# Two transformer blocks with gated feed-forward, attention, convolution, retention and cross-attention

A Trainium2 kernel in Tile, and a series of changes to it. Each change is traced through the code, then its result is given.

`_plan` cuts all weights into chunks of at most `CH` = 2048 columns, and `_Weights` streams them from DRAM into `raw` tiles with three slots. ScalarE copies each slice of a chunk into an F32R tile `hi`, VectorE writes the remainder `raw - hi` into `lo`, and `get` hands both parts of a block to TensorE. `mm3` adds three products per block in PSUM: high by high, high by low and low by high. `_Core.step` and `run` interleave these slices with the work that empties PSUM banks, taken from five `ps` and three `po` slots. The framework derives the waits between engines from the tile accesses and gives each tag its slots in the order of first writes.

## The inputs

The reference program's inputs, by name, type and shape:

~~~text
x: float32 [1, 256, 1024]
meta_tokens: float32 [16, 1024]
rel_bias_table: float32 [32, 8]
ffn1_norm: float32 [1, 1024]
ffn1_w_in: float32 [1, 1024, 5632]
ffn1_w_out: float32 [1, 2816, 1024]
mix_norm: float32 [1, 1024]
w_in: float32 [1, 1024, 4360]
forget_bias: float32 [1, 8]
fox_q_norm: float32 [1, 64]
fox_k_norm: float32 [1, 64]
swa_q_norm: float32 [1, 64]
swa_k_norm: float32 [1, 64]
swa_sinks: float32 [1, 8]
w_branch_fox: float32 [1, 512, 1024]
w_branch_swa: float32 [1, 512, 1024]
w_out: float32 [1, 1024, 1024]
ffn2_norm: float32 [1, 1024]
ffn2_w_in: float32 [1, 1024, 5632]
ffn2_w_out: float32 [1, 2816, 1024]
mem_2: float32 [1, 256, 1024]
positions_2: int32 [1, 256]
norm_mix_w_2: float32 [1024]
w_in_2: float32 [1024, 2560]
conv_w_2: float32 [31, 512]
conv_b_2: float32 [512]
conv_ln_w_2: float32 [512]
conv_ln_b_2: float32 [512]
ret_gn_w_2: float32 [512]
w_out_2: float32 [1024, 1024]
norm_xattn_w_2: float32 [1024]
norm_mem_w_2: float32 [1024]
xq_w_2: float32 [1024, 1024]
xkv_w_2: float32 [1024, 2048]
xo_w_2: float32 [1024, 1024]
norm_mlp_w_2: float32 [1024]
mlp_up_w_2: float32 [1024, 4096]
mlp_down_w_2: float32 [4096, 1024]
norm_f_w_2: float32 [1024]
~~~

## The kernel

This version passes the check below. Parts that the changes do not touch are left out, as marked.

~~~python
import math
from contextlib import ExitStack
import numpy as np
import concourse.bass as bass
import concourse.tile as tile
from concourse import mybir
from concourse._compat import with_exitstack
F32 = mybir.dt.float32
F32R = mybir.dt.float32r
I32 = mybir.dt.int32
AF = mybir.ActivationFunctionType
ALU = mybir.AluOpType
AX = mybir.AxisListType
P = 128
D = 1024
KD = D // P
SEQ = 256
NMETA = 16
T1 = SEQ + NMETA
TP = 288
XP = 320
LINE = 64
SHIFT, SHIFT1 = 13, 16
WITH_META = ("f1g", "d1", "ka", "fa", "va")
DFF = 2816
MF = DFF // P
DFF2 = 4096
MF2 = DFF2 // P
H = 8
EPS = 1e-6
BIG = 1e30
CH = 2048
LOOK = 4096
LN_EXP = "natural_log_exp_and_others"
SILU = "silu_and_others"
_RATE = (3, 3, 3, 4, 4.8)
def _plan():
    chunks = []
    def tiles(tag, name, m, ks, col, n=P):
        return [((tag, m, k), name, k, col, n) for k in ks]
    def pairs(tag, name, ms, per=2, base=0):
        ms = list(ms)
        for i in range(0, len(ms), per):
            blocks = []
            for m in ms[i : i + per]:
                blocks += tiles(tag, name, m, range(KD), base + m * P)
            chunks.append(blocks)
    def glu(tag, name, ms, off_g, off_u):
        for m in ms:
            blocks = []
            for k in range(KD):
                blocks.append(((tag + "g", m, k), name, k, off_g + m * P, P))
                blocks.append(((tag + "u", m, k), name, k, off_u + m * P, P))
            chunks.append(blocks)
    def down(tag, name, kt, per):
        for m in range(KD):
            for k0 in range(0, kt, per):
                chunks.append(tiles(tag, name, m, range(k0, min(k0 + per, kt)), m * P))
# ... lines 59 to 72 left out
    for i in range(1, KD, 2):
        blocks = []
        for m in range(i, min(i + 2, KD)):
            blocks += tiles("bf", "w_branch_fox", m, range(4), m * P)
            blocks += tiles("bs", "w_branch_swa", m, range(4), m * P)
        chunks.append(blocks)
    pairs("wo", "w_out", range(KD))
    glu("f2", "ffn2_w_in", range(MF), 0, DFF)
# ... lines 81 to 84 left out
    for k0 in (0, 4):
        chunks.append([(("rv", 0, k), "w_in_2", k, 1536, 512) for k in range(k0, k0 + 4)])
    pairs("rg", "w_in_2", range(4), base=2048)
    pairs("xk", "xkv_w_2", range(KD))
    for half in range(2):
        for k0 in (0, 4):
            chunks.append([(("xv", half, k), "xkv_w_2", k, 1024 + half * 512, 512) for k in range(k0, k0 + 4)])
    for ks in (range(4, KD), range(4)):
        for m0 in (0, 4):
            blocks = []
            for m in range(m0, m0 + 4):
                blocks += tiles("w2", "w_out_2", m, ks, m * P)
            chunks.append(blocks)
    pairs("xq", "xq_w_2", range(KD))
    pairs("xo", "xo_w_2", range(KD))
    pairs("up", "mlp_up_w_2", range(MF2))
    down("dn", "mlp_down_w_2", MF2, 16)
    at, where, start = 0, {}, []
    for c, blocks in enumerate(chunks):
        off = 0
        for key, _, _, _, n in blocks:
            where[key] = (c, off, n)
            off += n
        assert off <= CH
        start.append((at, off))
        at += off
    ends = []
    for c, blocks in enumerate(chunks):
        last = blocks[-1][0][:2]
        more = c + 1 < len(chunks) and chunks[c + 1][0][0][:2] == last
        e = c + 1 if more else c
        ends.append(start[e][0] + start[e][1])
    return chunks, where, start, ends, at
_CST0 = {"ones": (0, P), "eps": (P, 1), "one": (P + 1, 1), "invf": (P + 2, 1)}
_CST0_N = P + 3
_CST = {}
_CST_N = 0
# ... lines 122 to 124 left out
_CST_P = -(-_CST_N // 64) * 64
_OH_N = 384 + 272
def _bucket(d):
    n = np.maximum(d, 0)
    nf = np.maximum(n, 1).astype(np.float32)
    large = 16 + (np.log(nf / np.float32(16)) / np.float32(math.log(8.0)) * np.float32(16)).astype(np.int32)
    return np.where(n < 16, n, np.minimum(large, 31))
def _constants():
# ... lines 133 to 139 left out
    def put(name, a):
        o, w = _CST[name]
        c[: a.shape[0], o : o + w] = a
# ... lines 143 to 148 left out
    for p in range(P):
        if p % 32 < 16:
            sw[p + 16, p] = -1.0
        else:
            sw[p - 16, p] = 1.0
    put("swap", sw)
# ... lines 155 to 169 left out
    for jt, cols in ((0, np.arange(256)), (1, np.arange(128, 256))):
        jj, ii = (jt * P + np.arange(P))[:, None], cols[None]
        same, later = ii // 64 == jj // 64, ii // 64 > jj // 64
        for h in range(H):
            v = np.where(same, np.exp(lg[h] * np.abs(ii - jj)), np.where(later, np.exp(lg[h] * (ii - jj)), 0.0))
            dec[:, h, (0 if jt == 0 else 256) : (256 if jt == 0 else 384)] = v * 32.0 ** -0.5
    return {"c0": c0, "cst": c, "oh": oh, "ohm": mask, "dec": dec}
_PAR = {}
_PAR_N = 0
# ... lines 179 to 183 left out
def _pack(inp):
    f = np.float32
    a = {k: np.asarray(v) for k, v in inp.items()}
    w = {k: (v[0] if v.ndim == 3 else v) for k, v in a.items()}
    perm = np.concatenate([np.arange(64) + 64 * h for t in range(4) for h in (t, t + 4)])
    wi = w["w_in"]
# ... lines 190 to 194 left out
    w["w_branch_swa"] = w["w_branch_swa"][perm]
    chunks, _, _, _, total = _plan()
    flat = np.empty(total * P, f)
    at = 0
    for blocks in chunks:
        n = sum(b[4] for b in blocks)
        dst = flat[at * P : (at + n) * P].reshape(P, n)
        o = 0
        for _, name, k, col, bn in blocks:
            dst[:, o : o + bn] = w[name][k * P : (k + 1) * P, col : col + bn]
            o += bn
        at += n
    def feat(m):
        return np.ascontiguousarray(m.T.reshape(KD, P, -1).transpose(1, 0, 2))
    x, meta = a["x"][0], a["meta_tokens"]
    par = np.zeros((P, _PAR_N), f)
    def put(name, v):
        o, n = _PAR[name]
        par[: v.shape[0], o : o + n] = v
    for name, key in (("g_mix", "mix_norm"), ("g_f2", "ffn2_norm"), ("g_mix2", "norm_mix_w_2"),
                      ("g_xa", "norm_xattn_w_2"), ("g_mem", "norm_mem_w_2"), ("g_mlp", "norm_mlp_w_2"), ("g_f", "norm_f_w_2")):
        put(name, a[key].reshape(KD, P).T)
    for name, key in (("fq", "fox_q_norm"), ("fk", "fox_k_norm"), ("sq", "swa_q_norm"), ("sk", "swa_k_norm")):
        put(name, np.concatenate([a[key][0], a[key][0]])[:, None])
    put("fb", a["forget_bias"].reshape(H, 1))
    put("sink", np.broadcast_to(a["swa_sinks"].reshape(1, H), (P, H)))
    put("tab", a["rel_bias_table"])
    put("cw", a["conv_w_2"].reshape(31, 4, P).transpose(2, 1, 0).reshape(P, 124))
    for name, key in (("cb", "conv_b_2"), ("lw", "conv_ln_w_2"), ("lb", "conv_ln_b_2"), ("gn", "ret_gn_w_2")):
        put(name, a[key].reshape(4, P).T)
    out = {
        "ws": flat,
        "xt": feat(np.concatenate([x, meta, a["ffn1_norm"]])),
        "mt": feat(a["mem_2"][0]),
        "par": par,
        "pos": np.ascontiguousarray(np.broadcast_to(a["positions_2"].reshape(1, SEQ), (P, SEQ))),
    }
    out.update(_constants())
    return out
class _Weights:
    def __init__(self, nc, pool, ws):
        self.nc, self.pool, self.ws = nc, pool, ws
        chunks, self.where, self.start, self.ends, self.total = _plan()
        self.shift = [SHIFT1 if blocks[0][0][0] in WITH_META else SHIFT for blocks in chunks]
        self.raw, self.hi, self.lo = {}, {}, {}
        self.loaded = 0
        self.c, self.o = 0, 0
        self.begun = []
        self.done = 0
        self.used = 0
        self.free = 0
        self.beside = None
    def load(self, cuts=None, before=None):
        c = self.loaded
        if c >= len(self.start):
            return
        at, n = self.start[c]
        t = self.pool.tile([P, CH], F32, tag="raw", bufs=3, name=f"raw{c}")
        src = self.ws[at * P : (at + n) * P].rearrange("(p n) -> p n", n=n)
        cuts = cuts or [0, n]
        for i, (a, b) in enumerate(zip(cuts, cuts[1:])):
            if before:
                before(i)
            self.nc.sync.dma_start(t[:, a:b], src[:, a:b])
        self.raw[c] = t
        self.loaded += 1
    def _part(self, tag, c):
        t = self.pool.tile([P, CH + LINE], F32R, tag=tag, bufs=3, name=f"{tag}{c}")
        return t[:, self.shift[c] : self.shift[c] + CH]
    def _high(self, n):
        c, a = self.c, self.o
        at, size = self.start[c]
        if a == 0:
            self.hi[c] = self._part("hi", c)
            self.lo[c] = self._part("lo", c)
        b = min(a + n, size)
        self.nc.scalar.activation(self.hi[c][:, a:b], self.raw[c][:, a:b], AF.Copy)
        self.begun.append((c, a, b))
        self.c, self.o = (c + 1, 0) if b == size else (c, b)
    def piece(self, to, n=1024):
        if to is None or self.done >= to or self.done >= self.total:
            return False
        while sum(self.start[self.free]) <= self.used:
            self.free += 1
        while len(self.begun) < 2 and self.c < min(len(self.start), self.free + 3):
            self._high(n)
        c, a, b = self.begun.pop(0)
        if self.beside:
            self.beside((b - a) / 1024)
        self.nc.vector.tensor_tensor(self.lo[c][:, a:b], self.raw[c][:, a:b], self.hi[c][:, a:b].bitcast(F32),
                                     op=ALU.subtract)
        self.done = self.start[c][0] + b
        if b == self.start[c][1]:
            self.load()
        return True
    def split(self, to, n=1024):
        while self.piece(to, n):
            pass
    def span(self, key, to):
        c, off, _ = self.where[to]
        end = self.ends[c]
        c, off, _ = self.where[key]
        after = c
        while after + 1 < len(self.start) and self.start[after][0] < end:
            after += 1
        return end, max(self.start[c][0] + off + LOOK, self.ends[after])
    def get(self, key):
        c, off, n = self.where[key]
        self.used = max(self.used, self.start[c][0] + off + n)
        return self.hi[c][:, off : off + n], self.lo[c][:, off : off + n]
LATER = object()
class _Core:
    def __init__(self, nc, W):
        self.nc, self.W = nc, W
        self.pending, self.background = [], []
        self.table = None
    def run(self, work, to, n=1024):
        for g in work:
            if not hasattr(g, "__next__"):
                g = g()
                if not hasattr(g, "__next__"):
                    self.W.piece(to, n)
                    continue
            for said in g:
                if said is LATER:
                    self.pending.append(g)
                    break
                self.W.piece(to, n)
    def drain(self):
        while self.pending:
            work, self.pending = self.pending, []
            self.run(work, None)
    def back(self, n, to=None):
        for _ in range(min(n, len(self.background))):
            self.run([self.background.pop(0)], to)
    def step(self, key, mm, evac=(), hook=None, bg=1, last=False, to=None,
             ahead=True):
        W = self.W
# ... lines 333 to 338 left out
        work, self.pending = self.pending, []
        near = (min(to, W.done + 1024) if last else to) if ahead else None
        self.run(work, near)
        self.pending = list(evac) + self.pending
# ... lines 343 to 348 left out
    def use(self, which):
        if self.table != which:
            self.nc.scalar.preload_act_table_set(which)
            self.table = which
@with_exitstack
def _program(ctx, tc, I, out, probe=None):
    nc = tc.nc
    V, S, T = nc.vector, nc.scalar, nc.tensor
    probe = probe or (lambda name, ap: None)
    ctx.enter_context(tc.manual_schedule())
    base = ctx.enter_context(tc.tile_pool(name="base", bufs=1))
    wpool = ctx.enter_context(tc.tile_pool(name="wpool", bufs=3))
    psum = ctx.enter_context(tc.tile_pool(name="psum", bufs=5, space=bass.MemoryType.PSUM))
    psum_o = ctx.enter_context(tc.tile_pool(name="psum_o", bufs=3, space=bass.MemoryType.PSUM))
    scratch = ctx.enter_context(tc.tile_pool(name="scratch", bufs=1, space=bass.MemoryType.DRAM))
    uid = [0]
    def name(s):
        uid[0] += 1
        return f"{s}_{uid[0]}"
    spare, turn = [True], [0]
    def bank():
        turn[0] = (turn[0] + 1) % 8
        if spare[0] and turn[0] >= 5:
            return bank_o()
        return psum.tile([P, 512], F32, tag="ps", bufs=5, name=name("ps"))
    def bank_o():
        return psum_o.tile([P, 512], F32, tag="po", bufs=3, name=name("po"))
    def tmp(pool, tag, n=TP, bufs=2, dt=F32):
        t = pool.tile([P, -(-n // LINE) * LINE if pool is base else n], dt, tag=tag, bufs=bufs, name=name(tag))
        return t[:, :n]
    W = _Weights(nc, wpool, I["ws"])
    core = _Core(nc, W)
    use, step, background = core.use, core.step, core.background
    par = base.tile([P, 256], F32, name="par")[:, :_PAR_N]
    c0 = base.tile([P, 192], F32, name="c0")[:, :_CST0_N]
    cst = base.tile([P, _CST_P], F32, name="cst")[:, :_CST_N]
    hA = base.tile([P, KD, TP], F32, tag="hA", name="hA")
    hB = base.tile([P, KD, SEQ], F32, name="hB")
    XH = base.tile([P, KD, XP], F32R, name="XH")
    XL = base.tile([P, KD, XP], F32R, name="XL")
    BM = base.tile([P, 2368], F32, tag="BM", name="BM")[:, : H * 290].rearrange("p (h n) -> p h n", h=H)
    cosr = base.tile([P, SEQ], F32, name="cosr")
    sinr = base.tile([P, SEQ], F32, name="sinr")
    def load_x(a, b):
        nc.sync.dma_start(hA[:, a:b, : T1 + 1], I["xt"][:, a:b])
    cuts = (0, 1, 2, 4, 6, 8)
    W.load([256 * c for c in cuts], lambda i: load_x(cuts[i], cuts[i + 1]))
    W.load([0, CH // 2, CH])
    nc.sync.dma_start(c0, I["c0"])
    nc.sync.dma_start(par, I["par"])
    def prm(n, j=0, w=1):
        o, _ = _PAR[n]
        return par[:, o + j : o + j + w]
    def k0(n):
        o, w = _CST0[n]
        return c0[:, o : o + w]
    def kc(n):
        o, w = _CST[n]
        return cst[:, o : o + w]
    def c2(ap):
        return ap.rearrange("p (s c) -> p s c", c=P)
    def backwards(ap):
        return ap[:, :, ::-1]
    def wide(t):
        return t.rearrange("p a b -> p (a b)")
    def mm3(o, w, x, start, stop):
        T.matmul(o, w[0], x[0], start=start, stop=False)
        T.matmul(o, w[0], x[1], start=False, stop=False)
        T.matmul(o, w[1], x[0], start=False, stop=stop)
    def high(h_, src, gain=None):
        if gain is None:
            S.activation(h_, src, AF.Copy)
        else:
            S.activation(h_, src, AF.Copy, scale=gain)
    def low(l_, src, h_, gain=None):
        if gain is None:
            V.tensor_tensor(l_, src, h_.bitcast(F32), op=ALU.subtract)
        else:
            V.scalar_tensor_tensor(l_, src, gain, h_.bitcast(F32), op0=ALU.mult, op1=ALU.subtract)
    def squares(acc, src, m, n):
        if m == 0:
            S.activation(acc, src, AF.Square)
            return lambda: None
        sq = tmp(base, "sq")[:, :n]
        S.activation(sq, src, AF.Square)
        return lambda: V.tensor_tensor(acc, acc, sq, op=ALU.add)
    def finish(hm, m, n, gain, acc, hold=None):
        g = prm(gain, m)
        high(XH[:, m, :n], hm, g)
        if hold is None:
            add = squares(acc[:, :n], hm, m, n)
        yield True
        low(XL[:, m, :n], hm, XH[:, m, :n], g)
        if hold is None:
            add()
        else:
            hold.append(lambda: squares(acc[:, :n], hm, m, n)())
    def rsqrt(dst, src):
        use(LN_EXP)
        S.activation(dst, src, AF.Ln, bias=k0("eps")[: dst.shape[0]])
        S.activation(dst, dst, AF.Exp, scale=-0.5)
    def rms(acc, n):
        ps = bank()
        T.matmul(ps[:, :n], k0("ones"), acc, start=True, stop=True)
        r = tmp(base, "r")
        rsqrt(r[:, :n], ps[:, :n])
        return r
    def xs(k, n=SEQ):
        return XH[:, k, :n], XL[:, k, :n]
    def next_acc():
        return tmp(base, "acc")
    def products(tag, ms, x, evac, ks=range(KD), late=2, out=None, between=(), **kw):
        ks = list(ks)
        ps = {m: bank() for m in ms}
        out = out or (lambda t: t[:, :SEQ])
        def mm():
            cut = len(ks) - (late if len(ms) > 1 else 0)
            for part in (ks[:cut], ks[cut:]):
                for i, m in enumerate(ms):
                    for k in part:
                        mm3(out(ps[m]), W.get((tag, m, k)), x(k), k == ks[0], k == ks[-1])
                    if part and part[0] == ks[0] and i < len(between):
                        between[i]()
        step((tag, ms[0], ks[0]), mm, [lambda m=m: evac(m, ps[m]) for m in ms], to=(tag, ms[-1], ks[-1]), **kw)
    def ffn(f, d, n, h, gain, acc_in, acc_out, bg, together):
        with tc.tile_pool(name="ffn" + f, bufs=2, reuse_waits="tile") as pool:
            AH = pool.tile([P, MF, -(-n // LINE) * LINE], F32R, bufs=1, name="AH" + f)[:, :, :n]
            AL = pool.tile([P, MF, -(-n // LINE) * LINE], F32R, bufs=1, name="AL" + f)[:, :, :n]
            r = []
            stat_at = 0 if together else 1
            def stats():
                r.append(rms(acc_in[:, :n], n))
            def up(ms):
                gu = {m: (bank(), bank()) for m in ms}
                def mm():
                    cut = KD - 1 if len(ms) > 1 else KD
                    for part in (range(cut), range(cut, KD)):
                        for m in ms:
# ... lines 487 to 489 left out
                def evac(m):
                    g, u = gu[m]
                    while not r:
                        yield LATER
                    gr, s, a = tmp(pool, "gr")[:, :n], tmp(pool, "s")[:, :n], tmp(pool, "a")[:, :n]
# ... lines 495 to 498 left out
                    V.tensor_tensor(a, u[:, :n], s, op=ALU.mult)
                    high(AH[:, m], a)
                    yield
                    low(AL[:, m], a, AH[:, m])
                step((f + "g", ms[0], 0), mm, [lambda m=m: evac(m) for m in ms], hook=stats if ms[0] == stat_at else None,
                     bg=bg, last=ms[-1] == MF - 1, to=(f + "g", ms[-1], 0))
            def down(m, ps):
                t = tmp(pool, "t")[:, :n]
                V.scalar_tensor_tensor(t, ps[:, :n], 0.5, r[0][:, :n], op0=ALU.mult, op1=ALU.mult)
                V.tensor_tensor(h[:, m, :n], h[:, m, :n], t, op=ALU.add)
                yield from finish(h[:, m, :n], m, n, gain, acc_out)
            use(LN_EXP)
            if together:
                up((0, 1))
            for m in range(2 if together else 0, MF):
                up((m,))
            for m in range(KD):
                products(d, (m,), lambda k: (AH[:, k], AL[:, k]), down, ks=range(MF), out=lambda t: t[:, :n],
                         bg=bg, last=m == KD - 1)
    def attention_head(pool, st, h, s_of, mask_of, cut):
        def scores():
            ps = bank()
            at, parts = 0, []
            for qt in range(2):
                lhs, rhs = s_of(h, qt)
                n = rhs.shape[-1]
                T.matmul(ps[:, at : at + n], lhs, rhs, start=True, stop=True)
                parts.append(ps[:, at : at + n])
                at += n
            st["s", h] = parts
        def softmax():
            st["p", h] = []
            use(LN_EXP)
            both = []
            for qt, s in enumerate(st.pop(("s", h))):
                p = tmp(pool, "p", 276, bufs=4)[:, : s.shape[-1]]
                mn, sm = tmp(pool, "mn", 1, bufs=4), tmp(pool, "sm", 1, bufs=4)
# ... lines 536 to 540 left out
            for qt, p, sm in both:
                V.reciprocal(sm, sm)
                V.tensor_scalar(p[:, :P], p[:, :P], sm, None, op0=ALU.mult)
                if qt:
                    V.tensor_scalar(p[:, cut : cut + P], p[:, cut : cut + P], sm, None, op0=ALU.mult)
                S.activation(st["pm"][qt][:, h * NMETA : (h + 1) * NMETA], p[:, P : P + NMETA], AF.Copy, scale=sm)
                st["p", h].append(p)
        def rows():
            p0, p1 = st.pop(("p", h))
            ps = bank()
            T.transpose(ps[:, 0:P], p0[:, :P], kc("id"))
            T.transpose(ps[:, P : 2 * P], p1[:, :P], kc("id"))
            T.transpose(ps[:, 2 * P : 3 * P], p1[:, cut : cut + P], kc("id"))
            st["t", h] = ps
        def copy():
            pt = tmp(pool, "pt", 3 * P, bufs=2)
            S.activation(pt, st.pop(("t", h))[:, : 3 * P], AF.Copy)
            st["pt", h] = pt
        def values():
            pt = st.pop(("pt", h))
            t, e = h % 4, h // 4
            o = st["o"][t // 2][64 * e : 64 * e + 64, (t % 2) * SEQ : (t % 2 + 1) * SEQ]
            T.matmul(o, st["v"](h, 0), pt[:, :SEQ], start=t % 2 == 0, stop=False)
            T.matmul(o[:, P:], st["v"](h, 1), pt[:, SEQ:], start=False, stop=False)
        return scores, softmax, rows, copy, values
    def attention_end(pool, st, OH, OL):
        ps = bank()
        for qt in range(2):
            T.transpose(ps[:, qt * P : (qt + 1) * P], st["pm"][qt], kc("id"))
        pt = tmp(pool, "pmt", SEQ, bufs=2)
        S.activation(pt, ps[:, :SEQ], AF.Copy)
        yield LATER
        for t in range(4):
            T.matmul(st["o"][t // 2][:, (t % 2) * SEQ : (t % 2 + 1) * SEQ], st["vm"][:, t], pt,
                     start=False, stop=t % 2 == 1)
        for i in range(2):
            high(wide(OH[:, 2 * i : 2 * i + 2]), st["o"][i])
        yield
        for i in range(2):
            low(wide(OL[:, 2 * i : 2 * i + 2]), st["o"][i], wide(OH[:, 2 * i : 2 * i + 2]))
    def mixer(acc_in, acc_out):
        with tc.tile_pool(name="mixer", bufs=1, reuse_waits="tile") as pool:
            kz = pool.tile([P, H, T1], F32, tag="kz", name="kz")
            qz = pool.tile([P, H, SEQ], F32, tag="qz", name="qz")
            OFH = pool.tile([P, 4, SEQ], F32R, name="OFH")
            OFL = pool.tile([P, 4, SEQ], F32R, name="OFL")
            ks = pool.tile([P, 2, T1 + 1], F32, name="ks")
            qs = pool.tile([P, 4, SEQ], F32, name="qs")
            vf = pool.tile([P, 2, 512], F32, name="vf")
            vfm = pool.tile([P, 4, P], F32, name="vfm")
            vs = pool.tile([P, 2, P], F32, name="vs")
            vsm = pool.tile([P, 4, P], F32, name="vsm")
            gates = (hB, pool.tile([P, KD, SEQ], F32, name="gb"))
            pmf = [pool.tile([P, P], F32, tag="pm", bufs=4, name=f"pmf{i}") for i in range(2)]
            pms = [pool.tile([P, P], F32, tag="pm", bufs=4, name=f"pms{i}") for i in range(2)]
            gq = pool.tile([P, 2], F32, name="gq")
# ... lines 597 to 609 left out
            def project(tag, ms, evac, n=SEQ, width=P, **kw):
                products(tag, ms, lambda k: xs(k, n), evac, late=1, out=lambda t: t[:width, :n], **kw)
# ... lines 612 to 616 left out
                def root():
                    rc = tmp(pool, "rc")[:, :n]
                    rsqrt(rc, ss[:, :n])
                    return rc
                return root
            def forget(m, ps):
# ... lines 623 to 630 left out
                a, b = lf
                V.scalar_tensor_tensor(a[:, 272:], f[:, :SEQ], 0.0, g[:, :SEQ], op0=ALU.min, op1=ALU.subtract)
                V.scalar_tensor_tensor(a[:, 256:272], f[:, SEQ:], 0.0, g[:, SEQ:], op0=ALU.min, op1=ALU.subtract)
                s = 1
                while s < T1:
                    V.tensor_tensor(b[:, 256:], a[:, 256:], a[:, 256 - s : 256 + T1 - s], op=ALU.add)
                    a, b = b, a
# ... lines 638 to 655 left out
            def factor(dst, ps, turned):
                order = backwards if turned else lambda ap: ap
                V.tensor_tensor(dst, order(c2(ps[:, :SEQ])), order(c2(r[0][:, :SEQ])), op=ALU.mult)
            def query_like(ps, write, turned=False):
# ... lines 660 to 666 left out
            def key(m, ps):
                def write(e, q, x, rc):
                    for a, b, o in ((0, P, 0), (P, SEQ, 144), (SEQ, T1, P)):
                        V.scalar_tensor_tensor(kz[q, m + 4 * e, o : o + b - a], x[q, a:b], prm("fk")[q], rc[q, a:b],
                                               op0=ALU.mult, op1=ALU.mult)
                return key_like(ps, write)
            def query(m, ps):
                def write(x, rc):
                    for e in range(2):
                        q = slice(64 * e, 64 * e + 64)
                        V.scalar_tensor_tensor(qz[q, m + 4 * e], x[q], gq[q, 0:1], rc[q], op0=ALU.mult, op1=ALU.mult)
                return query_like(ps, write)
            def key_s(m, ps):
                def write(e, q, x, rc):
                    for a, b, o in ((0, P, 0), (P, SEQ, 145), (SEQ, T1, P)):
                        V.scalar_tensor_tensor(ks[q, e, o : o + b - a], x[q, a:b], prm("sk")[q], rc[q, a:b],
                                               op0=ALU.mult, op1=ALU.mult)
                return key_like(ps, write)
            def query_s(m, ps):
                def write(x, rc):
                    V.scalar_tensor_tensor(qs[:, m], x, gq[:, 1:2], rc, op0=ALU.mult, op1=ALU.mult)
                return query_like(ps, write, True)
            def value(ps, dst, meta):
# ... lines 690 to 699 left out
                yield LATER
                S.activation(dst, c2(vt[:, :SEQ]), AF.Copy)
                meta(vt[:, 2 * P : 3 * P])
            vmask = kc("vmask").rearrange("p (t f) -> p t f", f=P)
            def value_f(m, ps):
                return value(ps, vf[:, :, m * P : (m + 1) * P],
                             lambda vm: V.tensor_tensor(vfm[:, m], vm, vmask[:, m], op=ALU.mult))
            def value_s(m, ps):
                return value(ps, vs, lambda vm: V.tensor_tensor(vsm, vm.unsqueeze(1).broadcast_to((P, 4, P)), vmask,
                                                                op=ALU.mult))
            def gate(i):
                def evac(m, ps):
                    factor(c2(gates[i][:, m]), ps, i == 1)
                return evac
# ... lines 714 to 719 left out
            for m in range(4):
                project("va", (m,), value_f, T1)
            fill = [("kb", 0, key_s, T1)] + [("qb", m, query_s, SEQ) for m in range(4)] + [("vb", 0, value_s, T1)]
            fill += [("ga", m, gate(0), SEQ) for m in range(8)] + [("gb", m, gate(1), SEQ) for m in range(8)]
            def filler():
                tag, m, evac, n = fill.pop(0)
                project(tag, (m,), evac, n)
            filler()
            filler()
            spare[0] = False
            fox = {"pm": pmf, "vm": vfm, "o": [bank_o(), bank_o()],
# ... lines 731 to 734 left out
            for h in range(H):
                heads.append(attention_head(
                    pool, fox, h, lambda h, qt: (qz[:, h, qt * P : (qt + 1) * P], kz[:, h, : (T1 if qt else 144)]),
                    lambda h, qt: fmask[:, :T1] if qt else fmask[:, 144:288], 144))
            for h in range(H):
                heads.append(attention_head(
                    pool, swa, h,
                    lambda h, qt: (qs[:, h % 4, qt * P : (qt + 1) * P], ks[:, h // 4, : (T1 + 1 if qt else 145)]),
                    lambda h, qt: BM[:, h, :273] if qt else BM[:, h, 145:290], 145))
            total, done = len(fill), 0
            for i in range(18):
                if i < 16:
                    heads[i][0]()
                while fill and done < (i + 1) * total / 18:
                    filler()
                    done += 1
                if i < 16:
                    core.run([heads[i][1]], None)
                if 1 <= i <= 16:
                    heads[i - 1][2]()
                    heads[i - 1][3]()
                if i >= 2:
                    heads[i - 2][4]()
                if i == 9:
                    core.run([attention_end(pool, fox, OFH, OFL)], None)
                    swa["o"] = [bank_o(), bank_o()]
            OS = pool.tile([P, 8, SEQ], F32R, tag="kz", name="OS")
            OSH, OSL = OS[:, :4], OS[:, 4:]
            core.run([attention_end(pool, swa, OSH, OSL)], None)
            core.drain()
            spare[0] = True
            YH = base.tile([P, KD, SEQ], F32R, tag="BM", name="YH")
            YL = pool.tile([P, KD, SEQ], F32R, tag="qz", name="YL")
            def branch(m):
                ps = bank()
                def mm():
                    for k in range(4):
                        mm3(ps[:, :SEQ], W.get(("bf", m, k)), (OFH[:, k], OFL[:, k]), k == 0, k == 3)
                    for k in range(4):
                        mm3(ps[:, SEQ:], W.get(("bs", m, k)), (OSH[:, k], OSL[:, k]), k == 0, k == 3)
                def evac():
                    use(SILU)
                    y = tmp(pool, "y", 256 + T1)
                    for i in range(2):
                        S.activation(gates[i][:, m], gates[i][:, m], AF.Tanh, scale=0.5)
                    for i in range(2):
                        V.scalar_tensor_tensor(y[:, i * SEQ : (i + 1) * SEQ], gates[i][:, m], 1.0,
                                               ps[:, i * SEQ : (i + 1) * SEQ], op0=ALU.add, op1=ALU.mult)
                    V.tensor_tensor(c2(y[:, :SEQ]), c2(y[:, :SEQ]), backwards(c2(y[:, SEQ : 2 * SEQ])), op=ALU.add)
                    high(YH[:, m], y[:, :SEQ])
                    yield
                    low(YL[:, m], y[:, :SEQ], YH[:, m])
                step(("bf", m, 0), mm, [evac], last=m == KD - 1)
            for m in range(KD):
                branch(m)
            def merge(m, ps):
                V.scalar_tensor_tensor(hB[:, m], ps[:, :SEQ], 0.5, hA[:, m, :SEQ], op0=ALU.mult, op1=ALU.add)
                yield from finish(hB[:, m], m, SEQ, "g_f2", acc_out)
            for m in ((0, 1, 2), (3,), (4,), (5,), (6,), (7,)):
                products("wo", m, lambda k: (YH[:, k], YL[:, k]), merge, last=m[-1] == KD - 1)
    def memory(pool, MH, ML, accm):
        raw = pool.tile([P, KD, SEQ], F32, name="memraw")
        def one(k):
            high(MH[:, k], raw[:, k], prm("g_mem", k))
            add = squares(accm, raw[:, k], k, SEQ)
            yield
            low(ML[:, k], raw[:, k], MH[:, k], prm("g_mem", k))
            add()
        background.append(lambda: nc.sync.dma_start(raw, I["mt"]))
        background.extend([lambda: None] * 3)
        background.extend([lambda k=k: one(k) for k in range(KD)])
# ... lines 806 to 817 left out
    def mixer2(acc_in, acc_out, MH, ML, accm, kx, vx, rm, held):
        with tc.tile_pool(name="mixer2", bufs=1, reuse_waits="tile") as pool:
            dec = pool.tile([P, H, 384], F32, tag="dec", name="dec")
            krz = pool.tile([P, H, SEQ], F32, tag="krz", name="krz")
            U = pool.tile([P, 4, 30 + SEQ], F32, name="U")
            cv = pool.tile([P, 4, SEQ], F32, name="cv")
            rq = pool.tile([P, 2, SEQ], F32, name="rqT")
            vr = pool.tile([P, 2, 512], F32, tag="vr", name="vr")
            sg = pool.tile([P, 4, SEQ], F32, name="sg")
            cs = pool.tile([P, 2, SEQ], F32, name="cs")
            rmc = pool.tile([P, 2], F32, name="rmc")
# ... lines 829 to 841 left out
            def convolve(n):
                while n > 0:
                    some = [t for t in taps if t][:2]
                    if not some:
                        return 0.0
                    m, j = some[turns[0] % len(some)].pop(0)
                    V.scalar_tensor_tensor(cv[:, m], U[:, m, j : j + SEQ], prm("cw", m * 31 + j), cv[:, m],
                                           op0=ALU.mult, op1=ALU.add)
# ... lines 850 to 852 left out
            def beside(part):
                due[0] = convolve(due[0] + part * rate[0])
            W.beside = beside
            def glu(ms):
                ab = {m: (bank(), bank()) for m in ms}
                def mm():
                    cut = KD - 1 if len(ms) > 1 else KD
                    for part in (range(cut), range(cut, KD)):
                        for m in ms:
# ... lines 862 to 864 left out
                def evac(m):
# ... lines 866 to 876 left out
                    taps.append([(m, j) for j in range(1, 31)])
                step(("cg", ms[0], 0), mm, [lambda m=m: evac(m) for m in ms], hook=stats if ms[0] == 0 else None, bg=0,
                     to=("cg", ms[-1], 0))
            def rotary(ps, emit):
                q, x, y = tmp(pool, "br", SEQ), tmp(pool, "ar", SEQ), tmp(pool, "rx", SEQ)
                S.activation(q, ps[:, :SEQ], AF.Copy)
                sw = bank()
                T.matmul(sw[:, :SEQ], kc("swap"), q, start=True, stop=True)
# ... lines 885 to 893 left out
                def emit(x, y):
                    V.tensor_tensor(rq[:, m], x, y, op=ALU.add)
                    yield
                return rotary(ps, emit)
            def key(m, ps):
                def emit(x, y):
                    V.tensor_tensor(x, x, y, op=ALU.add)
                    yield
                    for i in range(4):
                        q = slice(32 * i, 32 * i + 32)
                        S.activation(krz[q, 4 * m + i], x[q], AF.Copy)
                return rotary(ps, emit)
            def value(ps):
                rt = r[1]
                for i in range(2):
                    S.activation(vr[:, i], ps[i], AF.Copy, scale=rt[:, i : i + 1])
            def gate(m, ps):
                g = tmp(pool, "br", SEQ)
                V.tensor_tensor(g, ps[:, :SEQ], r[0][:, :SEQ], op=ALU.mult)
                use(SILU)
                S.activation(sg[:, m], g, AF.Silu)
            def mem_key(m, ps):
                S.activation(kx[:, m], ps[:, :SEQ], AF.Copy)
            def mem_value(half):
                def evac(ps):
                    for i in range(2):
                        S.activation(vx[:, i, half * 512 : (half + 1) * 512], ps[i], AF.Copy, scale=rmc[:, i : i + 1])
                return evac
            def mx(k):
                return MH[:, k], ML[:, k]
            def row_factor():
                t = pool.tile([P, 2], F32, name="rt")
                ps = bank()
                for i in range(2):
                    T.matmul(ps[:, 2 * i : 2 * i + 2], acc_in[:, i * P : (i + 1) * P], k0("ones")[:, :2], start=True, stop=True)
                rsqrt(t, ps[:, 0:4:2])
                r.append(t)
# ... lines 931 to 942 left out
            fill += [lambda i=i: products_t("xv", i, mx, mem_value(i)) for i in range(2)]
            def filler():
                fill.pop(0)()
            rate[0] = _RATE[3]
            spare[0] = False
            st, yb = {}, [bank_o(), bank_o()]
            def scores(h):
                ps = bank()
                q = rq[:, h // 4]
                T.matmul(ps[:, :SEQ], krz[:, h, :P], q, start=True, stop=True)
                T.matmul(ps[:, SEQ:384], krz[:, h, P:], q[:, P:], start=True, stop=True)
                st[h] = ps
            def decay(h):
                p = tmp(pool, "pd", 384, bufs=4)
                V.tensor_tensor(p, st[h][:, :384], dec[:, h], op=ALU.mult)
                st[h] = p
# ... lines 959 to 978 left out
            y = pool.tile([P, 4, SEQ], F32, tag="y", name="y")
            sqy = pool.tile([P, 4, SEQ], F32, tag="vr", name="sqy")
            CH_ = pool.tile([P, KD, SEQ], F32R, tag="dec", name="CH")
            CL_ = pool.tile([P, KD, SEQ], F32R, tag="krz", name="CL")
# ... lines 983 to 1011 left out
                def mm():
                    for m in ms:
                        o = acc2[m // 2][:, (m % 2) * SEQ : (m % 2 + 1) * SEQ]
                        for k in ks:
                            mm3(o, W.get(("w2", m, k)), (CH_[:, k], CL_[:, k]), first and k == ks[0] and m % 2 == 0,
                                not first and k == ks[-1] and m % 2 == 1)
# ... lines 1018 to 1057 left out
    def cross(acc_in, acc_out, kx, vx, rm, held):
        with tc.tile_pool(name="cross", bufs=1, reuse_waits="tile") as pool:
            qx = pool.tile([P, KD, SEQ], F32, name="qx")
            OH = pool.tile([P, KD, SEQ], F32R, name="OXH")
            OL = pool.tile([P, KD, SEQ], F32R, name="OXL")
            r, st = [], {}
            def query(m, ps):
                V.scalar_tensor_tensor(qx[:, m], ps[:, :SEQ], 1.0 / 16.0, r[0][:, :SEQ], op0=ALU.mult, op1=ALU.mult)
# ... lines 1066 to 1107 left out
            def parts(h):
                o = st.pop(("o", h))
                oh, ol = wide(OH[:, 2 * h : 2 * h + 2]), wide(OL[:, 2 * h : 2 * h + 2])
                high(oh, o)
                yield
                low(ol, o, oh)
            use(LN_EXP)
            def rest():
                for add in held:
                    add()
# ... lines 1118 to 1140 left out
            def last_values():
                values(3)
                core.run([lambda: parts(3)], None)
            def merge(m, ps):
                V.tensor_tensor(hB[:, m], hB[:, m], ps[:, :SEQ], op=ALU.add)
                yield from finish(hB[:, m], m, SEQ, "g_mlp", acc_out)
# ... lines 1147 to 1149 left out
    def mlp(acc_in, acc_out):
        with tc.tile_pool(name="mlp", bufs=2, reuse_waits="tile") as pool:
            AH = pool.tile([P, MF2, SEQ], F32R, bufs=1, name="AHm")
            AL = pool.tile([P, MF2, SEQ], F32R, bufs=1, name="ALm")
            r = []
            def stats():
                q = rms(acc_in[:, :SEQ], SEQ)
                V.tensor_tensor(q[:, :SEQ], q[:, :SEQ], q[:, :SEQ], op=ALU.mult)
                r.append(q)
# ... lines 1159 to 1194 left out
    def bias_strips(pool):
        oh = pool.tile([P, _OH_N], F32, name="oh")
        ohm = pool.tile([H, _OH_N], F32, name="ohm")
        row = pool.tile([H, _OH_N], F32, name="row")
        drow = scratch.tile([H, _OH_N], F32, name="drow")
        def loads():
            nc.sync.dma_start(oh, I["oh"])
            nc.sync.dma_start(ohm, I["ohm"])
# ... lines 1203 to 1210 left out
        def store():
            nc.sync.dma_start(drow, row)
# ... lines 1213 to 1221 left out
    def angles(pool):
        posi = pool.tile([P, SEQ], I32, name="posi")
# ... lines 1224 to 1230 left out
        def ts(o, i, s1, s2, o1, o2):
            add(lambda: V.tensor_scalar(o, i, s1, s2, op0=o1, op1=o2))
        def axpy(o, i, c, b):
            add(lambda: V.scalar_tensor_tensor(o, i, c, b, op0=ALU.mult, op1=ALU.add))
# ... lines 1235 to 1257 left out
        def sines():
            use(SILU)
            S.activation(sinr, a, AF.Sin)
            S.activation(cosr, t, AF.Sin)
# ... lines 1262 to 1278 left out
    with tc.tile_pool(name="early", bufs=1, side="right") as early:
# ... lines 1280 to 1290 left out
    MH = base.tile([P, KD, SEQ], F32R, tag="hA", name="MH")
    ML = base.tile([P, KD, SEQ], F32R, tag="BM", name="ML")
    accm = base.tile([P, SEQ], F32, name="accm")
    rm = base.tile([P, SEQ], F32, name="rm")
    with tc.tile_pool(name="mem", bufs=1, side="right", reuse_waits="tile") as mpool:
# ... lines 1296 to 1301 left out
    with tc.tile_pool(name="kvm", bufs=1, side="right", reuse_waits="tile") as kv:
        kx = kv.tile([P, KD, SEQ], F32, name="kx")
        vx = kv.tile([P, 2, D], F32, name="vx")
# ... lines 1305 to 1312 left out
def kernel(**inputs):
# ... lines 1314 to 1317 left out
    I = {k: nc.dram_tensor(f"in_{k}_dram", v.shape, mybir.dt.from_np(v.dtype), kind="ExternalInput").ap()
         for k, v in arrays.items()}
    out = nc.dram_tensor("out_0_dram", (P, KD, SEQ), F32, kind="ExternalOutput").ap()
# ... lines 1321 to 1326 left out
~~~

## The check

Each version is built for the chip and then run in the instruction-level simulator with its race detector on. The run must end, and the outputs must be finite and agree with the reference within bounds. A version can fail by a data race (a PSUM bank conflict among them), a semaphore race, a deadlock, NaN or inf, wrong values, a read of memory that it has not written, or a refusal by the build. The simulator fills memory that was never written with NaN and refuses most reads of bytes that still belong to an earlier tile. Tile gives a tile its slot at its first write; tiles of one tag take their slots in the order in which the code first writes them, while other ready work may be reordered; a deadlock over slots is found when the kernel is built.

## Change 1, to the kernel above

~~~diff
--- before.py
+++ after.py
@@ -235,7 +235,17 @@
     def __init__(self, nc, pool, ws):
         self.nc, self.pool, self.ws = nc, pool, ws
         chunks, self.where, self.start, self.ends, self.total = _plan()
-        self.shift = [SHIFT1 if blocks[0][0][0] in WITH_META else SHIFT for blocks in chunks]
+        self.shift = [(SHIFT1, SHIFT1) if blocks[0][0][0] in WITH_META else (SHIFT, SHIFT) for blocks in chunks]
+        odd = [s for s in range(LINE // 2) if s % 4]
+        for c, blocks in enumerate(chunks):
+            if blocks[0][0][0] == "f1g":
+                s = odd.pop(0)
+                self.shift[c] = (s, s + LINE // 2)
+            elif blocks[0][0][0] == "d1":
+                if not odd:
+                    odd = [t + LINE // 2 for t in range(LINE // 2) if t % 4][-6:] + [t for t in range(16) if t % 4][:8]
+                s = odd.pop(0)
+                self.shift[c] = (s, s)
         self.raw, self.hi, self.lo = {}, {}, {}
         self.loaded = 0
         self.c, self.o = 0, 0
@@ -259,8 +269,12 @@
         self.raw[c] = t
         self.loaded += 1
     def _part(self, tag, c):
-        t = self.pool.tile([P, CH + LINE], F32R, tag=tag, bufs=3, name=f"{tag}{c}")
-        return t[:, self.shift[c] : self.shift[c] + CH]
+        return self.pool.tile([P, CH + LINE], F32R, tag=tag, bufs=3, name=f"{tag}{c}")
+    def _halves(self, a, b):
+        return [(a, CH // 2), (CH // 2, b)] if a < CH // 2 < b else [(a, b)]
+    def _cols(self, t, c, a, b):
+        at = self.shift[c][a // (CH // 2)]
+        return t[:, at + a : at + b]
     def _high(self, n):
         c, a = self.c, self.o
         at, size = self.start[c]
@@ -268,7 +282,8 @@
             self.hi[c] = self._part("hi", c)
             self.lo[c] = self._part("lo", c)
         b = min(a + n, size)
-        self.nc.scalar.activation(self.hi[c][:, a:b], self.raw[c][:, a:b], AF.Copy)
+        for i, j in self._halves(a, b):
+            self.nc.scalar.activation(self._cols(self.hi[c], c, i, j), self.raw[c][:, i:j], AF.Copy)
         self.begun.append((c, a, b))
         self.c, self.o = (c + 1, 0) if b == size else (c, b)
     def piece(self, to, n=1024):
@@ -281,8 +296,9 @@
         c, a, b = self.begun.pop(0)
         if self.beside:
             self.beside((b - a) / 1024)
-        self.nc.vector.tensor_tensor(self.lo[c][:, a:b], self.raw[c][:, a:b], self.hi[c][:, a:b].bitcast(F32),
-                                     op=ALU.subtract)
+        for i, j in self._halves(a, b):
+            self.nc.vector.tensor_tensor(self._cols(self.lo[c], c, i, j), self.raw[c][:, i:j],
+                                         self._cols(self.hi[c], c, i, j).bitcast(F32), op=ALU.subtract)
         self.done = self.start[c][0] + b
         if b == self.start[c][1]:
             self.load()
@@ -301,7 +317,7 @@
     def get(self, key):
         c, off, n = self.where[key]
         self.used = max(self.used, self.start[c][0] + off + n)
-        return self.hi[c][:, off : off + n], self.lo[c][:, off : off + n]
+        return self._cols(self.hi[c], c, off, off + n), self._cols(self.lo[c], c, off, off + n)
 LATER = object()
 class _Core:
     def __init__(self, nc, W):
~~~

The change gives each weight chunk a pair of column shifts, one per half, and routes the writes and reads of `hi` and `lo` through `_cols`, splitting at `CH // 2`. Two things are to be checked: whether every block that `get` returns lies within one half of its chunk, and whether each pair in `self.shift` keeps the halves disjoint and inside `CH + LINE` columns.

In an `f1g` chunk `glu` lays 16 blocks of `P` = 128 columns, so every offset is a multiple of 128 and `CH // 2` = 1024 falls between two blocks. Only these chunks get unequal entries. Pairs such as `(s, s)` or `(SHIFT, SHIFT)` give `_cols` the same `at` in either half. `_high` and `piece` cut their slices at 1024 through `_halves`, so no access to an `f1g` chunk carries one entry across the boundary, and each block is read at the columns where it was written.

`odd` starts with 24 values between 1 and 31; `glu` opens one chunk per m, and `MF` = 22. The first half ends at s + 1024 and the second starts at s + 1056, so they are disjoint. The second ends at s + 2080, which is 2111 for s = 31. A `d1` chunk takes at most 63 and, with at most 2048 columns, ends at 63 + 2048 = 2111 at the latest; the shifts 13 and 16 end lower. The tile has `CH + LINE` = 2112 columns. An odd column is a 4-byte multiple, which is the alignment that the Trainium skill's "SBUF — State Buffer" asks of a 4-byte operand.

Verdict: it passes the check.

Result: the version passed the check.

## Change 2, to the kernel above

~~~diff
--- before.py
+++ after.py
@@ -259,8 +259,12 @@
         self.raw[c] = t
         self.loaded += 1
     def _part(self, tag, c):
-        t = self.pool.tile([P, CH + LINE], F32R, tag=tag, bufs=3, name=f"{tag}{c}")
-        return t[:, self.shift[c] : self.shift[c] + CH]
+        return self.pool.tile([P, CH + LINE], F32R, tag=tag, bufs=3, name=f"{tag}{c}")
+    def _halves(self, a, b):
+        return [(a, CH // 2), (CH // 2, b)] if a < CH // 2 < b else [(a, b)]
+    def _cols(self, t, c, a, b):
+        at = self.shift[c][a // (CH // 2)]
+        return t[:, at + a : at + b]
     def _high(self, n):
         c, a = self.c, self.o
         at, size = self.start[c]
~~~

The change makes `_part` return the whole tile instead of a shifted slice and adds the methods `_halves` and `_cols`, leaving `_high`, `piece` and `get` as they were. Two things are to be checked: whether `_high`, `piece` and `get` address the same columns of `hi` and `lo`, and whether no executed path makes `_cols` subscript an integer entry of `self.shift`.

`_part` now hands out a tile of `CH + LINE` = 2112 columns, starting at column 0. `_high` writes `self.hi[c][:, a:b]` from `raw` columns a:b, with b at most `size`, and `_plan` asserts that a chunk has at most 2048 columns. `piece` reads `hi` and `raw` at a:b and writes `lo` at a:b. `get` returns `off : off + n` of both, and `where` keeps that range inside the chunk. The shift has dropped out of all three methods together, so each block is read at the columns written for it. The last 64 columns are outside every one of these ranges. Tag, shape and `bufs=3` are unchanged, so the slots are too.

`self.shift` still holds integers, and `_cols` subscripts an entry, which would raise a TypeError if it ran. The diff brings in the names `_halves` and `_cols` only as definitions. The code outside the diff also runs in the kernel above, where a call of either name would raise an AttributeError. The three printed methods slice the tiles directly, so the subscript is never evaluated.

Verdict: it passes the check.

Result: the version passed the check.

## Change 3, on top of change 1

~~~diff
--- before.py
+++ after.py
@@ -282,8 +282,7 @@
             self.hi[c] = self._part("hi", c)
             self.lo[c] = self._part("lo", c)
         b = min(a + n, size)
-        for i, j in self._halves(a, b):
-            self.nc.scalar.activation(self._cols(self.hi[c], c, i, j), self.raw[c][:, i:j], AF.Copy)
+        self.nc.scalar.activation(self.hi[c][:, a:b], self.raw[c][:, a:b], AF.Copy)
         self.begun.append((c, a, b))
         self.c, self.o = (c + 1, 0) if b == size else (c, b)
     def piece(self, to, n=1024):
~~~

The change makes `_high` write `hi[c]` with one activation over columns `a:b` of the tile, in place of per-half writes through `_cols`. Two things are to be checked: whether every `hi` column that `piece` and `get` read through `_cols` has been written for that chunk, and whether each such column holds the high part of the `raw` column paired with it.

`_high` writes `hi[c]` at a:b, and over a chunk its slices cover columns 0 to `size` − 1. Chunk 0 has 2048 columns, since the cuts of its load end at 256 · 8. `piece` still reads `self._cols(self.hi[c], c, i, j)`, that is columns at + i to at + j. Every entry of `self.shift` is at least 1, and the first `f1g` chunk pops s = 1 and gets the pair (1, 33). The last subtraction of the chunk then reads `hi` up to, and not including, column 33 + 2048 = 2081. Columns 2048 to 2080 of that `hi` tile have no writer, and chunk 0 is the first owner of its slot. The subtraction reads memory that was never written.

Column at + i of `hi` holds the high part of `raw` column at + i, while the subtraction pairs it with `raw` column i. This second fault is already in the first slice. It stops nothing there: `piece` begins two slices before it pops one, so the columns that its subtraction reads are written, and only `lo` gets wrong numbers. The run ends at the unwritten columns, before any output is compared.

Verdict: it reads memory that it has not written, or goes out of bounds.

Result: the version read memory that it had not written, or went out of bounds.

~~~text
RuntimeError: Attempt to read data for sbuf tensor hi0_100 (id: 19) accessed memory that's partially uninitialized
~~~

## Change 4, on top of change 1

~~~diff
--- before.py
+++ after.py
@@ -282,8 +282,7 @@
             self.hi[c] = self._part("hi", c)
             self.lo[c] = self._part("lo", c)
         b = min(a + n, size)
-        for i, j in self._halves(a, b):
-            self.nc.scalar.activation(self._cols(self.hi[c], c, i, j), self.raw[c][:, i:j], AF.Copy)
+        self.nc.scalar.activation(self.hi[c][:, a:b], self.raw[c][:, a:b], AF.Copy)
         self.begun.append((c, a, b))
         self.c, self.o = (c + 1, 0) if b == size else (c, b)
     def piece(self, to, n=1024):
@@ -317,7 +316,7 @@
     def get(self, key):
         c, off, n = self.where[key]
         self.used = max(self.used, self.start[c][0] + off + n)
-        return self._cols(self.hi[c], c, off, off + n), self._cols(self.lo[c], c, off, off + n)
+        return self.hi[c][:, off : off + n], self.lo[c][:, off : off + n]
 LATER = object()
 class _Core:
     def __init__(self, nc, W):
~~~

The change makes `_high` write `hi[c]` and `get` return `hi[c]` and `lo[c]` at plain tile columns, while `piece` keeps addressing both through `_cols`. Two things are to be checked: whether the `hi` columns that `piece` subtracts are those `_high` wrote for the same `raw` columns, and whether the `lo` columns that `get` returns are those `piece` wrote.

`_high` writes `hi` at a:b, so chunk 0 fills columns 0 to 2047. `piece` reads `hi` through `_cols` at at + i to at + j, and every entry of `self.shift` is at least 1; the first `f1g` chunk has (1, 33). The subtraction takes `raw` column i with the high part of `raw` column at + i, so `lo` gets wrong numbers. The last slice also reads `hi` up to column 2080, past what `_high` wrote.

`piece` writes `lo` through the same `_cols`: its first column is 0 + 1, and columns 1025 to 1056 stay empty between the halves. `get` returns `self.lo[c][:, off : off + n]`, which for the block at offset 0 is columns 0 to 127. Column 0 of chunk 0's `lo` has no writer, and no earlier tile held the slot. `mm3` feeds that block to TensorE as `w[1]`. The block needs only the first two slices, while the overrun of `hi` belongs to the last slice, whose last `raw` columns come with the fifth DMA of the chunk. The matmul on `lo` is met first and reads unwritten memory.

Verdict: it reads memory that it has not written, or goes out of bounds.

Result: the version read memory that it had not written, or went out of bounds.

~~~text
RuntimeError: Attempt to read data for sbuf tensor lo0_101 (id: 20) accessed memory that's partially uninitialized
~~~
